# A change to a kernel

A Trainium2 kernel in raw Bass. Each change is traced through the code before it is run; then its result is given, and at the end why.

## The inputs

From the reference program:

~~~python
D_MODEL = 2048
BATCH = 1
SEQ = 512
DEPTH = 1
CHUNK = 64
N_PREV_CHUNKS = 8
BAND = (N_PREV_CHUNKS + 1) * CHUNK
ATTN_HEADS = 8
ATTN_HEAD_DIM = 128
ATTN_WIDTH = ATTN_HEADS * ATTN_HEAD_DIM
REL_CLIP = 128
SSM_WIDTH = D_MODEL // 2
SSM_GROUP = 16
SSM_GROUPS = SSM_WIDTH // SSM_GROUP
SSM_STATE = 64
DT_MIN = 0.001
DT_MAX = 0.1
IN_SPLITS = (ATTN_WIDTH, 2 * ATTN_WIDTH, 3 * ATTN_WIDTH, 3 * ATTN_WIDTH + SSM_WIDTH,
             3 * ATTN_WIDTH + SSM_WIDTH + D_MODEL)
IN_WIDTH = 3 * ATTN_WIDTH + SSM_WIDTH + 2 * D_MODEL
PEER_HEADS = 8
PEER_NKEYS = 128
PEER_EXPERTS = PEER_NKEYS * PEER_NKEYS
PEER_HALF = 128
PEER_QDIM = 2 * PEER_HALF
PEER_TOPK = 16
PEER_BLOCK = 128
PLE_DIM = 256
LN_EPS = 1e-5
kernel_name = "hybrid_chunk_attn_s5_peer_deepnorm"
~~~

The reference program's inputs, by name, type and shape:

~~~text
x: float32 [1, 512, 2048]
p: float32 [1, 1, 512, 256]
ln_in_g: float32 [2048]
ln_in_b: float32 [2048]
w_in: float32 [1, 2048, 8192]
attn_rel_bias: float32 [1, 8, 257]
ssm_lam_re: float32 [1, 64, 64]
ssm_lam_im: float32 [1, 64, 64]
ssm_log_dt: float32 [1, 64]
ssm_b_re: float32 [1, 64, 64, 16]
ssm_b_im: float32 [1, 64, 64, 16]
ssm_c_re: float32 [1, 64, 16, 64]
ssm_c_im: float32 [1, 64, 16, 64]
ssm_d: float32 [1, 64, 16]
w_ssm_glu: float32 [1, 1024, 1024]
w_attn_up: float32 [1, 1024, 2048]
w_ssm_up: float32 [1, 1024, 2048]
w_mix_out: float32 [1, 2048, 2048]
ln1_g: float32 [1, 2048]
ln1_b: float32 [1, 2048]
w_peer_q: float32 [1, 2048, 2048]
peer_sub_keys: float32 [1, 8, 2, 128, 128]
peer_u: float32 [1, 16384, 2048]
peer_v: float32 [1, 16384, 2048]
ple_w_in: float32 [1, 256, 2048]
ple_norm_g: float32 [1, 2048]
ple_w_gate: float32 [1, 2048, 2048]
ln2_g: float32 [1, 2048]
ln2_b: float32 [1, 2048]
~~~

## The kernel

This version passes the check below. Parts that the changes do not touch are left out, as marked.

~~~python
import concourse.bass as bass
import numpy as np
from concourse import mybir
F32 = mybir.dt.float32
F32R = mybir.dt.float32r
U32 = mybir.dt.uint32
ALU = mybir.AluOpType
ACT = mybir.ActivationFunctionType
AX = mybir.AxisListType
P = 128
S = 512
D = 2048
TT = S // P
DC = D // P
HEADS, DH = 8, 128
W2 = 1024
WC = W2 // P
GROUPS, GCH, ST = 64, 16, 64
LC = 8
NC = S // LC
# ... lines 21 to 23 left out
RH, NK, TOPK = 8, 128, 16
# ... lines 25 to 29 left out
SD = TD * P
SB_EARLY = HEADS
PAIRS = SB // 2
LAST_ORDER = ((0, 0), (0, 1), (1, 0), (1, 1), (0, 2), (1, 2))
PICKS = RH * TOPK
TURN_BANKS = 7
# ... lines 36 to 41 stand in the diff
ALPHA = 2.0 ** 0.25
SCALE = DH ** -0.5
SL = 2048
HALF = SL // 2
N_IN = 64
N_GLU = 4
N_UP = 16
N_OUT, N_Q, N_GATE = 16, 16, 16
N_U, N_V = 128, 128
AT_GLU = N_IN
AT_UP = AT_GLU + N_GLU
AT_OUT = AT_UP + N_UP
AT_Q = AT_OUT + N_OUT
# ... lines 55 to 59 left out
BLK_UP = BLK_GLU + 2 * N_GLU
BLK_OUT = BLK_UP + 2 * N_UP
BLK_Q = BLK_OUT + N_OUT
# ... lines 63 to 67 left out
EV_Q = BLK_OUT - BLK_GLU
# ... lines 69 to 92 left out
        last = eng.scalar_tensor_tensor(o_im, ta, -1.0, tb, ALU.mult, ALU.subtract)
    else:
        last = eng.tensor_tensor(o_im, ta, tb, ALU.add)
    eng.drain()
    return last
def build_trunk(nc, x, p_t, vecs, weights, band_ext, lam_re, lam_im, log_dt, b_in, c_in, d_skip,
# ... lines 99 to 105 left out
    def sb(name, shape, at, dt=F32):
# ... lines 107 to 110 left out
    whi = [sb(f"whi{i}", [P, SL], ring_at + 16 * kb + 8 * kb * i, F32R) for i in range(2)]
# ... lines 112 to 115 left out
    y_attn = sb("y_attn", [P, WC, S], c_at)
    y_ssm = sb("y_ssm", [P, WC, S], c_at + 16 * kb)
# ... lines 118 to 142 left out
    y_cs = w("y_cs", [P, LC, NC], 28)
# ... lines 144 to 168 left out
    ya_hi = sb("ya_hi", [P, WC, S], a_at, F32R)
    ya_lo = sb("ya_lo", [P, WC, S], a_at + 16 * kb, F32R)
    y2_hi = sb("y2_hi", [P, WC, S], a_at + 32 * kb, F32R)
    y2_lo = sb("y2_lo", [P, WC, S], a_at + 48 * kb, F32R)
    res = sb("res", [P, TT, D], a_at)
    emb = sb("emb", [P, TT, D], a_at + 32 * kb)
    ys_hi = w("ys_hi", [P, WC, S], 0, F32R)
    ys_lo = w("ys_lo", [P, WC, S], 16, F32R)
# ... lines 177 to 185 left out
    p_sb = w("p_sb", [P, 2, S], 64)
# ... lines 187 to 228 left out
    def block_sb(name, at, dt=F32):
# ... lines 230 to 234 left out
    p_hi = [block_sb(f"p_hi{k}", at[0], F32R) for k, at in enumerate(prod_at)]
    p_lo = [block_sb(f"p_lo{k}", at[1], F32R) for k, at in enumerate(prod_at)]
    p_sum = [block_sb(f"p_sum{k}", at[1]) for k, at in enumerate(prod_at)]
    t_at = [a_at + 48 * kb, a_at, a_at + 16 * kb, a_at + 32 * kb]
    t_hi = [sb(f"t_hi{n}", [P, WC, HN], at, F32R) for n, at in enumerate(t_at)]
    t_lo = [sb(f"t_lo{n}", [P, WC, HN], at + 8 * kb, F32R) for n, at in enumerate(t_at)]
    t_sum = [sb(f"t_sum{n}", [P, WC, HN], at + 8 * kb) for n, at in enumerate(t_at)]
# ... lines 242 to 258 left out
    ps = [nc.alloc_psum_tensor(f"bank{i}", [P, S], F32) for i in range(8)]
    ps_p, ps_s, ps_t, ps_x, ps_y = ps[0:2], ps[2:4], ps[4:6], ps[6], ps[7]
    ps_u = ps[2:4]
    out_banks = [ps[4:8], ps[0:4]]
    gate_banks = [[ps[b] for b in (2, 3, 6, 7)], [ps[b] for b in (0, 1, 4, 5)]]
# ... lines 264 to 269 stand in the diff
    res_d = dram("res_d", [TT, P, D])
    h12_d = dram("h12_d", [2, P, WC, HN])
    gate_d = dram("gate_d", [2 * DC, P, S])
    u_d = dram("u_d", [P, LC, NC])
    k_d = dram("k_d", [GCH, CB_G, (2 * LC - 1) * GCH])
# ... lines 275 to 278 left out
    band_d = dram("band_d", [HEADS, P, 2 * P])
    y_d = dram("y_d", [P, CB_G, NC])
    sem = {}
    def sm(name):
        sem[name] = nc.alloc_semaphore(name)
        return sem[name]
    raw_landed = [sm("raw_landed0"), sm("raw_landed1")]
    hi_made, lo_made, blk_done, evac = sm("hi_made"), sm("lo_made"), sm("blk_done"), sm("evac")
# ... lines 287 to 295 left out
    turn_hi, turn_lo, h0_stored = sm("turn_hi"), sm("turn_lo"), sm("h0_stored")
# ... lines 297 to 301 left out
    bu_done, h_filled, scanned, y_done = sm("bu_done"), sm("h_filled"), sm("scanned"), sm("y_done")
    y_made, y_stored, y_landed = sm("y_made"), sm("y_stored"), sm("y_landed")
    qkv_made, v_turned, v_made = sm("qkv_made"), sm("v_turned"), sm("v_made")
    sc_done, max_made, exp_made, prob_made = sm("sc_done"), sm("max_made"), sm("exp_made"), sm("prob_made")
    pt_done, pt_made, pv_done = sm("pt_done"), sm("pt_made"), sm("pv_done")
    g_stored = [sm("g_stored0"), sm("g_stored1")]
    band_laid = sm("band_laid")
    split_hi_made, split_lo_made, glu_made = sm("split_hi_made"), sm("split_lo_made"), sm("glu_made")
    gates_landed = [sm("gates_landed0"), sm("gates_landed1")]
    sig_made, merged, res_landed = sm("sig_made"), sm("merged"), sm("res_landed")
    mt_turned, mt_used = sm("mt_turned"), sm("mt_used")
    tile_done, out_added, gate_read, gate_used = sm("tile_done"), sm("out_added"), sm("gate_read"), sm("gate_used")
    ple_landed, ln1_landed, pw_done, pw_evac = sm("ple_landed"), sm("ln1_landed"), sm("pw_done"), sm("pw_evac")
    keys_landed, emb_g_landed = sm("keys_landed"), sm("emb_g_landed")
    sq_made, ms_ready, rms_ready = sm("sq_made"), sm("ms_ready"), sm("rms_ready")
    picks_made, exps_made, places_made = sm("picks_made"), sm("exps_made"), sm("places_made")
    zeros_made, zeros_laid = sm("zeros_made"), sm("zeros_laid")
    gate_placed = [sm(f"gate_placed{t}") for t in range(TD)]
# ... lines 320 to 323 left out
    branch_made = sm("branch_made")
# ... lines 325 to 353 left out
    with block:
# ... lines 355 to 359 left out
        def _(sp):
            def load_slab(n, slot):
                sp.wait_ge(lo_made, 2 * n + 1)
                sp.dma_start(raw[slot][:, :], weights[bass.ds(n, 1), :, :].rearrange("a p n -> (a p) n")
                             ).then_inc(raw_landed[slot], 16)
# ... lines 365 to 383 left out
            with sp.Fori(0, HEADS) as i:
# ... lines 385 to 387 left out
                for b in range(8):
# ... lines 389 to 391 left out
                    if b == 1:
                        sp.wait_ge(max_made, TT * i + 1)
                        bias = band_d[bass.ds(i, 1)].rearrange("a p n -> (a p) n")
                        sp.dma_start(band[:, 0:192], bias[:, 0:192]).then_inc(band_landed, 16)
                        sp.dma_start(band[64:P, 192:256], bias[64:P, 192:256]).then_inc(band_landed, 16)
                    if b == 2:
                        sp.wait_ge(u_stored, 16 * (i + 1))
                        for s in range(LC):
                            sp.dma_start(u_sc[GCH * s:GCH * (s + 1), :, :],
                                         u_d.rearrange("(g c) s n -> s c g n", c=GCH)[s]).then_inc(u_landed, 16)
                    if b == 4:
                        sp.wait_ge(k_zeroed, 33)
                        sp.wait_ge(k_stored, 32 * (i + 1) + 16)
                        for s in range(LC):
                            sp.dma_start(toep[GCH * s:GCH * (s + 1), :, :],
                                         k_d[:, :, (LC - 1 - s) * GCH:(LC - 1 - s) * GCH + P]
                                         ).then_inc(toep_landed, 16)
                    if b == 7:
                        sp.wait_ge(y_stored, 16 * (i + 1))
                        for g in range(CB_G):
                            sp.dma_start(y_cs[GCH * g:GCH * (g + 1), :, :],
                                         y_d.rearrange("(s c) g n -> g c s n", c=GCH)[g]).then_inc(y_landed, 16)
            def row(j):
                return vecs[j:j + 1, :].rearrange("a d -> (a d)").partition_broadcast(P)
            with sp.Fori(AT_GLU // 2 + 1, AT_UP // 2) as j:
                for s in range(2):
                    load_slab(2 * j + s, s)
            with sp.Fori(AT_UP // 2, AT_OUT // 2) as j:
                for s in range(2):
                    load_slab(2 * j + s, s)
            def load_wide(at, i):
                sp.wait_ge(lo_made, 2 * (at + i) + 1)
# ... lines 424 to 434 stand in the diff
            sp.dma_start(ln_b[:, :], row(3)).then_inc(ln1_landed, 16)
            sp.dma_start(pw_sb[:, :, :], ple_w).then_inc(ple_landed, 16)
            sp.dma_start(p_sb[:, :, :], p_t).then_inc(ple_landed, 16)
            for i in range(N_OUT - 4, N_OUT):
                load_wide(AT_OUT, i)
# ... lines 440 to 443 left out
            sp.wait_ge(pw_evac, 16)
            sp.dma_start(emb_g[:, :], row(4)).then_inc(emb_g_landed, 16)
            sp.dma_start(keys[:, :, :], keys_t).then_inc(keys_landed, 16)
            with sp.Fori(AT_Q // 2 + 1, AT_GATE // 2) as j:
# ... lines 448 to 452 left out
            for j in range(N_GATE // 2):
# ... lines 454 to 458 left out
                for z in range(4):
                    sp.dma_start(gates_d[bass.ds(4 * j + z, 1)].rearrange("a b p t -> p (a b) t"),
                                 zeros[:, :].unsqueeze(1).to_broadcast([P, 4, SD])).then_inc(zeros_laid, 16)
            saves = ([(res_d[t], res[:, t, :], res_stored) for t in range(TT)]
                     + [(h12_d[n], tile[:, 0:WC, HN:].bitcast(F32), h12_stored) for n, tile in enumerate((h1_hi, h1_lo))])
# ... lines 464 to 487 left out
            for n, tile in enumerate((h1_hi, h1_lo)):
                sp.dma_start(tile[:, 0:WC, HN:].bitcast(F32), h12_d[n]).then_inc(h12_back, 16)
# ... lines 490 to 509 left out
            for t in range(TT):
                load_late(4 + t)
                sp.dma_start(res[:, t, :], res_d[t]).then_inc(res_back, 16)
# ... lines 513 to 552 left out
            for nth, t in enumerate(LN2_ORDER):
                sp.wait_ge(h_ready, 2 * TT - pool_count(2) + nth + 1)
                sp.dma_start(out[t * P:(t + 1) * P, :], res[:, t, :]).then_inc(out_stored, 16)
            sp.wait_ge(out_stored, 16 * TT)
            sp.wait_ge(h0_stored, 16 * TT)
        @block.gpsimd
        def _(pool):
# ... lines 560 to 602 left out
            def low_part(j, slot):
                for half in range(2):
                    part = slice(half * HALF, (half + 1) * HALF)
                    pool.wait_ge(hi_made, 4 * j + 2 * slot + half + 1)
                    pool.tensor_tensor(wlo[slot][:, part], raw[slot][:, part],
                                       whi[slot][:, part].bitcast(F32), ALU.subtract).then_inc(lo_made, 1)
# ... lines 609 to 691 left out
        def _(act):
            copy = ACT.Copy
# ... lines 694 to 703 left out
            def turned_hi(t):
                for g in range(4):
                    act.wait_ge(turned, 4 * t + g + 1)
                    act.activation(h1_hi[:, 4 * g:4 * g + 4, t * P:(t + 1) * P],
                                   turn_bank(t, g)[:, :].rearrange("p (c t) -> p c t", c=4), copy).then_inc(turn_hi, 1)
            act.wait_ge(k_zeroed, 1)
            for q in (0, CB_Q):
                act.dma_start(k_d[:, q:q + CB_Q, 0:(LC - 1) * GCH], k_tab[0:GCH, :, 0:(LC - 1) * GCH]
# ... lines 712 to 714 left out
            def first_hi(slot, half):
                act.wait_ge(raw_landed[slot], 16)
                part = slice(half * HALF, (half + 1) * HALF)
                act.activation(whi[slot][:, part], raw[slot][:, part], copy).then_inc(hi_made, 1)
            for t in range(TT):
                std_of(0, t)
                act.wait_ge(rstd_ready, t + 1)
                for part in (slice(0, D),) if t < TD else (slice(512 * n, 512 * (n + 1)) for n in range(4)):
                    act.activation(xt[:, t, part], xt[:, t, part], copy, scale=rstd[:, t:t + 1]).then_inc(x_normed, 1)
                if t == 2:
                    act.wait_ge(b_turned, 1)
                    act.activation(b_cols[:, :], ps[0][:, 0:DC], copy).then_inc(b_cols_made, 1)
                if t == 1:
                    for half in range(2):
                        first_hi(0, half)
            act.wait_ge(b_cols_made, 1)
            for c in range(DC):
                act.wait_ge(x_turned, c + 1)
                act.activation(h0_hi[:, c, :], ps[1 + c % TURN_BANKS][:, :], ACT.Identity, bias=b_cols[:, c:c + 1]
                               ).then_inc(h0_rounded, 1)
                if c in (5, 9):
                    first_hi(1, c // 9)
# ... lines 737 to 743 stand in the diff
                    act.wait_ge(raw_landed[slot], 16 * (4 * i + nxt // 2 + 1))
                    act.wait_ge(blk_done, 8 * i + b + 1)
                    for half in range(2):
                        cols = slice(half * HALF, (half + 1) * HALF)
                        act.activation(whi[slot][:, cols], raw[slot][:, cols], copy).then_inc(hi_made, 1)
                def wait_block(b):
                    act.wait_ge(blk_done, 8 * i + b + 2)
                def step(b):
                    split_next(b)
                    wait_block(b)
                def store_gate(j):
                    act.wait_ge(g_stored[j % 2], 16 * (2 * i + j // 2 + 1))
                    act.activation(g_out[j % 2][:, :], ps_p[j % 2][:, :], copy)
                    act.drain()
                    act.dma_start(gate_d[bass.ds(4 * i + j, 1)].rearrange("a p n -> (a p) n"),
                                  g_out[j % 2][:, :]).then_inc(g_stored[j % 2], 16)
# ... lines 760 to 764 left out
                def s5_out():
                    act.wait_ge(y_done, i + 1)
                    act.activation(y_sc[:, :, :], ps_x[:, :].rearrange("p (g n) -> p g n", n=NC), copy)
                    act.drain()
                    act.dma_start(y_d, y_sc[:, :, :]).then_inc(y_stored, 16)
                if not begins:
                    split_next(0)
                wait_block(0)
                act.wait_ge(bb_made, 1)
                act.activation(u_cs[:, :, :], ps_p[0][:, :].rearrange("p (c s) -> p s c", s=LC), copy)
# ... lines 775 to 777 left out
                act.activation(q_h[:, :], ps_p[1][:, :], copy).then_inc(qkv_made, 1)
# ... lines 779 to 786 left out
                step(2)
                if begins:
                    input_map()
                act.activation(k_h[:, :], ps_p[0][:, :], copy).then_inc(qkv_made, 1)
                act.wait_ge(k_made, i + 1)
                for r in range(2):
                    act.dma_start(k_d[:, r::2, (LC - 1) * GCH:], k_tab[GCH * r:GCH * (r + 1), :, :]
                                  ).then_inc(k_stored, 16)
                act.wait_ge(bu_done, i + 1)
                act.activation(h_st[:, :, :, 1:], ps_s[0][:, :].rearrange("p (r q n) -> p r q n", r=2, q=CB_Q),
                               copy).then_inc(h_filled, 1)
                step(3)
                act.activation(v_h[:, :], ps_p[1][:, :], copy).then_inc(qkv_made, 1)
                step(4)
                store_gate(0)
                split_next(5)
# ... lines 803 to 805 left out
                store_gate(1)
                act.wait_ge(v_turned, i + 1)
                act.activation(v_keys[:, :, :], ps_t[0][:, :].rearrange("p (k n) -> p k n", k=TT),
                               copy).then_inc(v_made, 1)
                split_next(6)
                exps(2)
                exps(3)
                s5_out()
                wait_block(6)
                store_gate(2)
                for t in range(TT):
                    act.wait_ge(pt_done, TT * i + t + 1)
# ... lines 818 to 840 stand in the diff
                act.wait_ge(used_sem, used)
                for half in range(2):
                    part = slice(half * HALF, (half + 1) * HALF)
                    act.activation(whi[slot][:, part], raw[slot][:, part], copy).then_inc(hi_made, 1)
            with act.Fori(0, N_GLU // 2) as j:
                for s in range(2):
                    m = 4 * j + 2 * s
                    next_hi(AT_GLU, j, s, blk_done, BLK_GLU + m)
                    act.wait_ge(glu_made, m + 1)
                    for half in range(2):
                        act.wait_ge(blk_done, BLK_GLU + m + half + 1)
                        act.activation(glu_s[half][:, :], ps_p[half][:, :], ACT.Sigmoid).then_inc(evac, 1)
            def load_gates(d, k):
# ... lines 854 to 860 stand in the diff
                    d = 2 * j + s
                    next_hi(AT_UP, j, s, blk_done, BLK_UP + 2 * d)
                    act.wait_ge(merged, d + 1)
                    if not (last and s == 1):
                        load_gates(d + 1, (s + 1) % 2)
                    act.wait_ge(gates_landed[s], 32 * (j + 1))
                    act.activation(gates[s][:, :, :], gates[s][:, :, :], ACT.Sigmoid).then_inc(sig_made, 1)
# ... lines 868 to 877 stand in the diff
                        o = 2 * j + s
                        next_hi(AT_Q, j, s, blk_done, BLK_Q + o)
                        act.wait_ge(blk_done, BLK_Q + o + 1)
                        act.wait_ge(mt_turned, o + 1)
# ... lines 882 to 894 stand in the diff
            for t in range(TD):
                normalise_1(t)
            for q in range(2):
                embedding_out(q)
            normalise_1(TD)
# ... lines 900 to 903 left out
            def squares(o):
                act.drain()
                act.activation(junk[:, :], emb[:, :, :].rearrange("p t d -> p (t d)")[:, bass.ds(o * 1024, 1024)],
                               ACT.Square, accum_out=sq_sum[:, bass.ds(o, 1)]).then_inc(sq_made, 1)
# ... lines 908 to 911 left out
            def gates_of(g):
                act.wait_ge(blk_done, BLK_GATE + 4 * g + 4)
# ... lines 914 to 916 left out
            for o in range(N_GATE):
                next_hi(AT_GATE, o // 2, o % 2, blk_done, BLK_GATE + o)
# ... lines 919 to 921 left out
            def expert_hi(slot, landed):
                act.wait_ge(raw_landed[slot], 16 * landed)
                for half in range(2):
                    part = slice(half * HALF, (half + 1) * HALF)
                    act.activation(whi[slot][:, part], raw[slot][:, part], copy).then_inc(hi_made, 1)
# ... lines 927 to 933 left out
            def expert_out(j, s, blk, banks):
                act.wait_ge(blk_done, blk + 1)
                act.wait_ge(mt_turned, N_Q + 2)
                act.wait_ge(act_stored[s % 2], 32 * (2 * j + s // 2) + 16)
                act.activation(mt[s % 2][:, :], banks[s % 2][:, :], ACT.Gelu_apprx_tanh).then_inc(evac, 1)
                store_acts(j, s)
            def experts(j, lasts=False):
                for s in range(4):
# ... lines 942 to 944 left out
                    else:
                        act.wait_ge(blk_done, BLK_U + e)
# ... lines 947 to 949 left out
                    if lasts and s < 2:
                        for n in ((2, 1), (3, 0))[s]:
                            act.wait_ge(t_summed, {2: 1, 1: 2, 3: 3, 0: 4}[n])
                            act.activation(t_hi[n][:, :, :], t_sum[n][:, :, :], copy).then_inc(t_rounded, 1)
            def round_product(k, of):
                act.activation(p_hi[k][:, :], of, copy).then_inc(prod_hi, 1)
# ... lines 956 to 964 left out
            def first_products():
                act.wait_ge(blk_done, BLK_U + U_PLAIN - 1)
# ... lines 967 to 970 left out
            def block_out(i, g, h):
                act.wait_ge(outs_added, 14 * g + 7 * h + (21, 20)[i])
                act.wait_ge(act_stored[i], 32 * (U_PLAIN // 2 + 2 * g + h) + 16)
                act.activation(mt[i][:, :], (c_1, c_2)[i][:, :], ACT.Gelu_apprx_tanh).then_inc(e_made, 1)
                store_acts(U_PLAIN // 4 + g, 2 * h + i)
            def fast_pair(g, h, begins=False, ends=False, lays=True):
# ... lines 977 to 982 left out
                act.activation(x1[:, :], bank[0][:, 0:HN], copy).then_inc(x1_made, 1)
                if begins:
                    act.wait_ge(t_made, 4)
                    act.activation(h1_hi[:, 0:WC, HN:], t_hi[0][:, :, :], copy)
                    act.activation(h1_lo[:, 0:WC, HN:], t_lo[0][:, :, :], copy).then_inc(t1_moved, 1)
# ... lines 988 to 1012 left out
            act.wait_ge(blk_done, BLK_U + U_PLAIN)
# ... lines 1014 to 1027 left out
            with act.Fori(0, U_LATE // 4) as j:
                for s in range(4):
                    n = 4 * j + s
                    act.wait_ge(blk_done, BLK_U + U_PLAIN + n)
                    expert_hi((s + 1) % 2, RAW_LATE + 2 * j + (s + 1) // 2 + 1)
                    expert_out(j + SB - U_LATE // 4, s, BLK_U + U_PLAIN + n, ps_p)
            def expert_pair(J, nxt, last):
                for m in range(7 if last else 8):
                    slot = (m + 1) % 2
                    act.wait_ge(raw_landed[slot], 16 * (RAW_V + 4 * J + (m + 1) // 2 + 1))
                    act.wait_ge(v_done, TD * (8 * J + m) + 1)
                    for half in range(2):
                        part = slice(half * HALF, (half + 1) * HALF)
                        act.activation(whi[slot][:, part], raw[slot][:, part], copy).then_inc(hi_made, 1)
                    if last:
                        continue
                    for b in ((0, 1) if m == 0 else (m + 1,) if m < 7 else ()):
                        act.wait_ge(ew_mul, 8 * J + b + 1)
                        act.activation(ew_hi[nxt][b // 4][:, b % 4, :], ew[:, b % 4, :], copy).then_inc(ew_hi_made, 1)
# ... lines 1047 to 1055 left out
        def _(pe):
            def block_of(bank, slot, n, rhs_hi, rhs_lo, chunk_ready=None, by_dve=None):
                if by_dve is not None:
                    pe.wait_ge(dve_lo_made, by_dve + 1)
                for half in range(2):
                    if by_dve is None:
                        pe.wait_ge(lo_made, 2 * n + half + 4)
# ... lines 1063 to 1070 left out
                last.then_inc(blk_done, 1)
# ... lines 1072 to 1083 left out
            def merged_ready(c):
                if c == 0:
                    pe.wait_ge(merged, DC - 2 + 1)
                elif c >= DC - 2:
                    pe.wait_ge(merged, c + 2)
            def wide_group(at, g, banks, left_hi, left_lo, ready=None, by_tile=False):
                for i in range(4):
                    pe.wait_ge(lo_made, 2 * (at + 4 * g + i) + 5)
                    hi, lo = (tile[i % 2][:, :].rearrange("p (s c n) -> p c s n", s=4, c=4) for tile in (whi, wlo))
# ... lines 1093 to 1098 left out
                    if by_tile and i == 3:
                        for t in range(TT):
                            for c in range(4):
                                last = chunk(t, c)
                            last.then_inc(tile_done if t < TD else blk_done, 1)
                    else:
# ... lines 1105 to 1109 left out
                        last.then_inc(blk_done, 1)
# ... lines 1111 to 1114 left out
            def first_block():
# ... lines 1116 to 1127 left out
                last.then_inc(blk_done, 1)
            pe.wait_ge(ident_made, 1)
            for t in range(TT):
                if t == 1:
                    pe.wait_ge(b_rows_landed, 16)
                    pe.transpose(ps[0][:, 0:DC], b_rows[:, :], ident[0:DC, 0:DC]).then_inc(b_turned, 1)
# ... lines 1134 to 1139 left out
            def head(i, begins, follows):
# ... lines 1141 to 1201 left out
                last.then_inc(y_done, 1)
# ... lines 1203 to 1215 left out
                last.then_inc(pv_done, 1)
                if follows:
                    blk(8)
            head(0, True, True)
            with pe.Fori(1, HEADS - 1) as i:
                head(i, False, True)
            head(HEADS - 1, False, False)
            def two_blocks(n, slot, blk, rhs, pieces=False):
                for half in range(2):
                    pe.wait_ge(lo_made, 2 * n + half + 4)
                    pe.wait_ge(evac, blk - BLK_GLU + half + 1)
# ... lines 1227 to 1245 stand in the diff
            for g in range(4):
                pe.wait_ge(out_added, 4 * g + 4)
                if g == 1:
                    pe.wait_ge(evac, EV_Q + 2)
                wide_group(AT_OUT, g, out_banks[g % 2], m_hi, m_lo, merged_ready if g == 0 else None, g == 3)
            pe.wait_ge(out_added, 8 + 12)
# ... lines 1252 to 1261 stand in the diff
                    turn(PLE_TURNS.index(q))
            def query(o, s, ready=None):
                pe.wait_ge(evac, EV_Q + o + 1)
                block_of(ps_p[s], s, AT_Q + o, h1_hi, h1_lo, ready)
            def key_scores(o, s):
# ... lines 1267 to 1269 left out
                for t in range(TT):
                    last = pe.matmul(ps_t[s][:, t * P:(t + 1) * P], mt[s][:, t * P:(t + 1) * P],
                                     keys[:, bass.ds(o, 1), :].rearrange("p a n -> p (a n)"), start=True, stop=True)
                last.then_inc(mt_turned, 1)
            query(0, 0, turned_ready)
            with pe.Fori(0, DC // 2 - 1) as j:
# ... lines 1276 to 1282 left out
            pe.wait_ge(pw_evac, 16)
            with pe.Fori(0, 2) as j:
# ... lines 1285 to 1298 left out
            def product(region, k, right):
                hi, lo = right
# ... lines 1301 to 1337 left out
            def expert_pair(J, now, last):
                pe.wait_ge(ew_made, 8 * (J + 1) + 1)
                for c in range(4):
# ... lines 1341 to 1343 left out
                    for k, t in LAST_ORDER if last and c == 3 else in_turn:
# ... lines 1345 to 1349 left out
                        hi, lo = ew_hi[now][k], ew_lo[now][k]
                        for b in range(4):
                            rows = slice(t * P, (t + 1) * P)
                            part = slice(b * 512, (b + 1) * 512)
# ... lines 1354 to 1364 left out
        def _(dve):
            def tt(o, a, b, op):
                return dve.tensor_tensor(o, a, b, op)
# ... lines 1368 to 1387 left out
            def turned_lo():
                for t in range(TT):
                    for g in range(4):
                        dve.wait_ge(turn_hi, 4 * t + g + 1)
                        part = slice(4 * g, 4 * g + 4), slice(t * P, (t + 1) * P)
                        tt(h1_lo[:, part[0], part[1]], turn_bank(t, g)[:, :].rearrange("p (c t) -> p c t", c=4),
                           h1_hi[:, part[0], part[1]].bitcast(F32), ALU.subtract).then_inc(turn_lo, 1)
# ... lines 1395 to 1452 left out
            for c in range(DC):
                dve.wait_ge(h0_rounded, c + 1)
                stt(h0_lo[:, c, :], ps[1 + c % TURN_BANKS][:, :], b_cols[:, c:c + 1], h0_hi[:, c, :].bitcast(F32), ALU.add,
                    ALU.subtract).then_inc(h0_made, 1)
# ... lines 1457 to 1475 left out
            with dve.Fori(0, HEADS) as i:
                dve.wait_ge(pv_done, i + 1)
# ... lines 1478 to 1527 left out
                for r in range(2):
                    rows = slice(ST * r, ST * (r + 1))
# ... lines 1530 to 1554 left out
                                      ALU.mult).then_inc(prob_made, 1)
                bias_and_max(0)
                bias_and_max(1)
                divide(0)
                divide(1)
                bias_and_max(2)
# ... lines 1561 to 1571 stand in the diff
                return tt(lo, src, hi.bitcast(F32), ALU.subtract)
            with dve.Fori(0, WC // 2) as j:
                for s in range(2):
                    m = 2 * j + s
                    dve.wait_ge(evac, m + 3)
                    at = bass.ds(m, 1)
                    y3 = glu_y[:, :].unsqueeze(1)
                    tt(y3, y_ssm[:, at, :], glu_s[s][:, :].unsqueeze(1), ALU.mult)
                    dve.drain()
                    split(y3, y2_hi[:, at, :], y2_lo[:, at, :]).then_inc(glu_made, 1)
                    dve.drain()
            with dve.Fori(0, DC // 2) as j:
                for s in range(2):
                    d = 2 * j + s
                    dve.wait_ge(sig_made, d + 1)
                    dve.wait_ge(blk_done, BLK_UP + 2 * d + 1)
                    tt(up_a[:, :], ps_p[0][:, :], gates[s][:, 0, :], ALU.mult).then_inc(evac, 1)
                    dve.wait_ge(blk_done, BLK_UP + 2 * d + 2)
                    tt(up_s[:, :], ps_p[1][:, :], gates[s][:, 1, :], ALU.mult).then_inc(evac, 1)
                    dve.drain()
                    tt(up_m[:, :], up_a[:, :], up_s[:, :], ALU.add)
                    dve.drain()
# ... lines 1594 to 1602 stand in the diff
                part = res[:, t, 512 * g:512 * (g + 1)]
                dve.scalar_tensor_tensor(part, part, ALPHA, out_banks[g % 2][t][:, :], ALU.mult,
                                         ALU.add).then_inc(out_added, 1)
            for g in range(3):
                dve.wait_ge(blk_done, BLK_OUT + 4 * g + 4)
                for t in range(TT):
                    out_tile(g, t)
                dve.drain()
                for t in range(TT):
                    quarter(res, t, g)
            for t in range(TT):
                if t < TD:
                    dve.wait_ge(tile_done, t + 1)
                else:
                    dve.wait_ge(blk_done, BLK_OUT + N_OUT)
                out_tile(3, t)
                dve.drain()
                quarter(res, t, 3)
# ... lines 1621 to 1624 left out
                if t == 2:
                    dve.wait_ge(ln1_landed, 32)
                    gain(res, ln_g, 1, 0)
            bias(res, ln_b, 0)
            scale(1, TD)
            for t in range(1, TT):
                gain(res, ln_g, 1, t)
                bias(res, ln_b, t)
# ... lines 1633 to 1650 left out
            def best_keys(first, end):
                with dve.Fori(first, end) as j:
                    for s in range(2):
# ... lines 1654 to 1658 left out
                        at = bass.ds(o, 1)
# ... lines 1660 to 1677 left out
            def embed(g, t):
                dve.wait_ge(gate_read, 8 + 4 * g + t + 1)
                at, add = bass.ds(g * 512, 512), emb_add[:, :, :].rearrange("p t n -> p (t n)").unsqueeze(1)
                tt(add, gate_s[t][:, :].unsqueeze(1), emb[:, t:t + 1, at], ALU.mult).then_inc(gate_used, 1)
# ... lines 1682 to 1684 left out
            def head_picks(j, embed):
# ... lines 1686 to 1698 left out
                at = bass.ds(j * TOPK, TOPK)
# ... lines 1700 to 1716 left out
            with dve.Fori(0, RH) as j:
                at, one, two = bass.ds(j * TOPK, TOPK), bass.ds(2 * j, 1), bass.ds(2 * j + 1, 1)
# ... lines 1719 to 1753 left out
            def weighted_lo(nxt, p):
                hi, lo = ew_hi[nxt][p // 4], ew_lo[nxt][p // 4]
                tt(lo[:, p % 4, :], ew[:, p % 4, :], hi[:, p % 4, :].bitcast(F32), ALU.subtract).then_inc(ew_made, 1)
            def low_part_of(n, slot):
                dve.wait_ge(hi_made, HI_LATE + 2 * n + 2)
                tt(wlo[slot][:, :], raw[slot][:, :], whi[slot][:, :].bitcast(F32), ALU.subtract).then_inc(dve_lo_made, 1)
# ... lines 1760 to 1788 left out
            tt(s_1, s_1, b_11[1], ALU.subtract).then_inc(t_summed, 1)
            dve.drain()
            for nth, n in enumerate((2, 1, 3, 0)):
                dve.wait_ge(t_rounded, nth + 1)
                tt(t_lo[n][:, :, :], t_sum[n][:, :, :], t_hi[n][:, :, :].bitcast(F32), ALU.subtract).then_inc(t_made, 1)
            HI_ORDER = (0, 2, 1, 3, 4, 5, 6)
            def product_lo(k, g, h):
# ... lines 1796 to 1799 left out
                tt(p_lo[k][:, :], of, p_hi[k][:, :].bitcast(F32), ALU.subtract).then_inc(prod_lo, 1)
            def sums_2_1(g, h):
# ... lines 1802 to 1805 left out
                tt(p_sum[2][:, :], a11, a21, ALU.subtract).then_inc(summed, 1)
                dve.drain()
                tt(p_sum[1][:, :], a22, p_sum[2][:, :], ALU.subtract).then_inc(summed, 1)
                dve.drain()
            def sums_3_6(g, h):
# ... lines 1811 to 1813 left out
                tt(a21, a12, p_sum[1][:, :], ALU.subtract).then_inc(summed, 1)
# ... lines 1815 to 1857 left out
            dve.wait_ge(blk_done, BLK_U + U_PLAIN - 1)
# ... lines 1859 to 1863 left out
            dve.wait_ge(blk_done, BLK_U + U_PLAIN)
# ... lines 1865 to 1882 left out
            def evacuate(J, c, t, done):
                dve.wait_ge(v_done, TD * (8 * J + 2 * c) + done + 1)
                part = res[:, t, c * 512:(c + 1) * 512]
                tt(part, part, ps[4 * ((c + 1) % 2) + t][:, :], ALU.add).then_inc(v_added, 1)
            def pick_weights(J):
                dve.wait_ge(act_landed, 128 * (J + 1))
                at = slice(8 * J, 8 * J + 8) if isinstance(J, int) else bass.ds(8 * J, 8)
# ... lines 1890 to 1927 left out
            J = PAIRS - 1
# ... lines 1929 to 2015 left out
~~~

## The check

Each version is built for the chip and then run in the instruction-level simulator with its race detector on. The run must end, and the outputs must be finite and agree with the reference within bounds. A version can fail by a data race, a semaphore race, a deadlock, NaN or inf, wrong values, a read of memory that it has not written, or a refusal by the build. The simulator fills memory that was never written with NaN and refuses most reads of bytes that still belong to an earlier tile.

## Change 1, to the kernel above

~~~diff
--- before.py
+++ after.py
@@ -36,6 +36,7 @@
 PLE_TURNS = (7, 11, 13, 14)
 ROWS = 4
 PLE = 256
+GLU_ORDER = (0, 4, 5, 1, 6, 7, 2, 3)
 LN2_ORDER = (TD,) + tuple(range(TD))
 POOL_TILES = ((), (), ())
 EPS = 1e-5
@@ -264,6 +265,8 @@
     def turn_bank(t, g):
         return ps[(4 * t + g) % 6]
     ps_pt = [ps_t[0], ps_t[1], ps_s[0], ps_s[1]]
+    def ple_bank(q):
+        return ps[4 + q % 4] if q < 8 else ps[6 + q % 2]
     def dram(name, shape):
         return nc.dram_tensor(name, shape, F32, kind="Internal").ap()
     h0_d = dram("h0_d", [TT, P, D])
@@ -424,11 +427,11 @@
                 sp.dma_start(raw[i % 2][:, :].rearrange("p (s n) -> p s n", s=4),
                              weights[at + i // 4 * 4:at + i // 4 * 4 + 4, :, i % 4 * 512:(i % 4 + 1) * 512
                                      ].rearrange("s p n -> p s n")).then_inc(raw_landed[i % 2], 16)
-            for i in range(2):
+            for i in range(3):
                 load_wide(AT_OUT, i)
             sp.wait_ge(merged, DC + 1)
             sp.dma_start(b_ln_in[:, :], row(1)).then_inc(ln_in_landed, 16)
-            for i in range(2, N_OUT - 4):
+            for i in range(3, N_OUT - 4):
                 load_wide(AT_OUT, i)
             sp.wait_ge(h_ready, TT)
             sp.dma_start(ln_g[:, :], row(2)).then_inc(ln1_landed, 16)
@@ -737,7 +740,9 @@
             act.wait_ge(x_normed, TD + 4)
             for t in range(TT):
                 act.dma_start(h0_d[t], xt[:, t, :]).then_inc(h0_stored, 16)
-            def head(i, begins):
+            def ssm_hi(c):
+                act.activation(ys_hi[:, c, :], y_ssm[:, c, :], copy).then_inc(split_hi_made, 1)
+            def head(i, begins, ends=False):
                 def split_next(b):
                     nxt = b + 1
                     slot = nxt % 2
@@ -818,23 +823,40 @@
                     act.activation(prob_t[:, 0:t + 1, t * P:(t + 1) * P],
                                    ps_pt[t][:, 0:(t + 1) * P].rearrange("p (k n) -> p k n", n=P),
                                    copy).then_inc(pt_made, 1)
-                step(7)
-                store_gate(3)
-                act.wait_ge(y_landed, 128 * (i + 1))
-                act.wait_ge(h0_stored, 16 * TT)
-                act.activation(y_ssm[:, bass.ds(i, 1), :].rearrange("p o (c s) -> p (o s) c", s=LC),
-                               y_cs[:, :, :], ACT.Gelu_apprx_tanh).then_inc(branch_made, 1)
-                act.wait_ge(pv_done, i + 2)
+                def ssm_gelu():
+                    act.wait_ge(y_landed, 128 * (i + 1))
+                    act.wait_ge(h0_stored, 16 * TT)
+                    act.activation(y_ssm[:, bass.ds(i, 1), :].rearrange("p o (c s) -> p (o s) c", s=LC),
+                                   y_cs[:, :, :], ACT.Gelu_apprx_tanh).then_inc(branch_made, 1)
+                if ends:
+                    split_next(7)
+                    for c in GLU_ORDER[0:2]:
+                        ssm_hi(c)
+                    ssm_gelu()
+                    act.drain()
+                    for c in GLU_ORDER[2:4]:
+                        ssm_hi(c)
+                    wait_block(7)
+                    store_gate(3)
+                    for c in GLU_ORDER[4:7]:
+                        ssm_hi(c)
+                    act.wait_ge(pv_done, i + 2)
+                    ssm_hi(GLU_ORDER[7])
+                else:
+                    step(7)
+                    store_gate(3)
+                    ssm_gelu()
+                    act.wait_ge(pv_done, i + 2)
                 act.activation(y_attn[:, bass.ds(i, 1), :], ps_y[:, :].unsqueeze(1), copy).then_inc(branch_made, 1)
             head(0, True)
-            with act.Fori(1, HEADS) as i:
+            with act.Fori(1, HEADS - 1) as i:
                 head(i, False)
+            head(HEADS - 1, False, True)
             act.wait_ge(g_stored[0], 16 * (2 * HEADS + 1))
             act.wait_ge(g_stored[1], 16 * (2 * HEADS + 1))
             act.wait_ge(branch_made, 2 * HEADS)
-            for hi, y in ((ys_hi, y_ssm), (ya_hi, y_attn)):
-                for c in range(0, WC, 2):
-                    act.activation(hi[:, c:c + 2, :], y[:, c:c + 2, :], copy).then_inc(split_hi_made, 1)
+            for c in range(0, WC, 2):
+                act.activation(ya_hi[:, c:c + 2, :], y_attn[:, c:c + 2, :], copy).then_inc(split_hi_made, 1)
             def next_hi(at, j, s, used_sem, used):
                 slot = (s + 1) % 2
                 act.wait_ge(raw_landed[slot], 16 * (at // 2 + j + 1 + s))
@@ -854,7 +876,7 @@
                 for h in range(2):
                     act.dma_start(gates[k][:, h, :], gate_d[bass.ds(d + DC * h, 1)].rearrange("a p n -> (a p) n")
                                   ).then_inc(gates_landed[k], 16)
-            act.wait_ge(split_lo_made, WC)
+            act.wait_ge(split_lo_made, WC + WC // 2)
             load_gates(0, 0)
             def up_pair(j, last):
                 for s in range(2):
@@ -868,10 +890,6 @@
             with act.Fori(0, DC // 2 - 1) as j:
                 up_pair(j, False)
             up_pair(DC // 2 - 1, True)
-            act.wait_ge(blk_done, BLK_OUT)
-            act.wait_ge(h0_stored, 16 * TT)
-            for t in range(TT):
-                act.dma_start(res[:, t, :], h0_d[t]).then_inc(res_landed, 16)
             def queries(start, end, more=None):
                 with act.Fori(start, end) as j:
                     for s in range(2):
@@ -882,13 +900,18 @@
                         act.activation(mt[s][:, :], ps_p[s][:, :], copy).then_inc(evac, 1)
                         if more is not None:
                             more(o)
-            with act.Fori(0, N_OUT // 2) as j:
+            for s in range(2):
+                next_hi(AT_OUT, 0, s, blk_done, BLK_OUT + s)
+                act.wait_ge(h0_stored, 16 * TT)
+                for t in (2 * s, 2 * s + 1):
+                    act.dma_start(res[:, t, :], h0_d[t]).then_inc(res_landed, 16)
+            with act.Fori(1, N_OUT // 2) as j:
                 for s in range(2):
                     next_hi(AT_OUT, j, s, blk_done, BLK_OUT + 2 * j + s)
             def embedding_out(q):
                 t, c = q // 4, q % 4
                 act.wait_ge(pw_done, q + 1)
-                act.activation(emb[:, t, c * 512:(c + 1) * 512], ps[6 + q % 2][:, :], copy).then_inc(pw_evac, 1)
+                act.activation(emb[:, t, c * 512:(c + 1) * 512], ple_bank(q)[:, :], copy).then_inc(pw_evac, 1)
             def normalise_1(t):
                 std_of(1, t)
                 normalise(res, 1, t)
@@ -1227,19 +1250,19 @@
                     if not pieces and half == 1:
                         pe.wait_ge(glu_made, WC + 1)
                     hi, lo = rhs[half]
-                    for c in range(WC):
-                        if pieces and c % 2 == 0:
-                            pe.wait_ge(split_lo_made, c // 2 + 1)
+                    for n_th, c in enumerate(GLU_ORDER if pieces else range(WC)):
+                        if pieces:
+                            pe.wait_ge(split_lo_made, n_th + 1)
                         part = slice(half * HALF + c * P, half * HALF + (c + 1) * P)
-                        pe.matmul(ps_p[half][:, :], whi[slot][:, part], hi[:, c, :], start=c == 0, stop=False)
+                        pe.matmul(ps_p[half][:, :], whi[slot][:, part], hi[:, c, :], start=n_th == 0, stop=False)
                         pe.matmul(ps_p[half][:, :], whi[slot][:, part], lo[:, c, :], start=False, stop=False)
                         last = pe.matmul(ps_p[half][:, :], wlo[slot][:, part], hi[:, c, :], start=False,
-                                         stop=c == WC - 1)
+                                         stop=n_th == WC - 1)
                     last.then_inc(blk_done, 1)
             with pe.Fori(0, N_GLU // 2) as j:
                 for s in range(2):
                     two_blocks(AT_GLU + 2 * j + s, s, BLK_GLU + 4 * j + 2 * s, [(ys_hi, ys_lo)] * 2, True)
-            pe.wait_ge(split_lo_made, WC)
+            pe.wait_ge(split_lo_made, WC + WC // 2)
             with pe.Fori(0, DC // 2) as j:
                 for s in range(2):
                     two_blocks(AT_UP + 2 * j + s, s, BLK_UP + 4 * j + 2 * s, [(ya_hi, ya_lo), (y2_hi, y2_lo)])
@@ -1252,10 +1275,10 @@
             pe.wait_ge(ple_landed, 32)
             for q in range(16):
                 t, c = q // 4, q % 4
-                if q >= 2:
-                    pe.wait_ge(pw_evac, q - 1)
+                if q >= 4:
+                    pe.wait_ge(pw_evac, q - 3 if q < 8 else q - 1)
                 for k in range(2):
-                    last = pe.matmul(ps[6 + q % 2][:, :], p_sb[:, k, t * P:(t + 1) * P],
+                    last = pe.matmul(ple_bank(q)[:, :], p_sb[:, k, t * P:(t + 1) * P],
                                      pw_sb[:, k, c * 512:(c + 1) * 512], start=k == 0, stop=k == 1)
                 last.then_inc(pw_done, 1)
                 if q in PLE_TURNS:
@@ -1561,11 +1584,20 @@
                 bias_and_max(3)
                 divide(2)
                 divide(3)
-            for n, (y, hi, lo) in enumerate(((y_ssm, ys_hi, ys_lo), (y_attn, ya_hi, ya_lo))):
-                for c in range(0, WC, 2):
-                    dve.wait_ge(split_hi_made, n * WC // 2 + c // 2 + 1)
-                    tt(lo[:, c:c + 2, :], y[:, c:c + 2, :], hi[:, c:c + 2, :].bitcast(F32),
-                       ALU.subtract).then_inc(split_lo_made, 1)
+            dve.wait_ge(y_done, HEADS)
+            for n_th, c in enumerate(GLU_ORDER):
+                if c == 5:
+                    dve.wait_ge(y_landed, 128 * HEADS)
+                elif c in (1, 2):
+                    dve.wait_ge(g_stored[c - 1], 16 * (2 * HEADS + 1))
+                elif c == 6:
+                    dve.wait_ge(branch_made, 2 * HEADS - 1)
+                dve.wait_ge(split_hi_made, n_th + 1)
+                tt(ys_lo[:, c, :], y_ssm[:, c, :], ys_hi[:, c, :].bitcast(F32), ALU.subtract).then_inc(split_lo_made, 1)
+            for n_th in range(WC // 2):
+                at = slice(2 * n_th, 2 * n_th + 2)
+                dve.wait_ge(split_hi_made, WC + n_th + 1)
+                tt(ya_lo[:, at, :], y_attn[:, at, :], ya_hi[:, at, :].bitcast(F32), ALU.subtract).then_inc(split_lo_made, 1)
             def split(src, hi, lo):
                 dve.tensor_copy(hi, src)
                 dve.drain()
@@ -1594,9 +1626,9 @@
                     at = bass.ds(d, 1)
                     split(up_m[:, :].unsqueeze(1), m_hi[:, at, :], m_lo[:, at, :]).then_inc(merged, 1)
                     dve.drain()
-            dve.wait_ge(res_landed, 16 * TT)
             dve.wait_ge(ln_in_landed, 32)
             for t in range(TT):
+                dve.wait_ge(res_landed, 32 * (t // 2 + 1))
                 bias(res, b_ln_in, t)
             dve.drain()
             def out_tile(g, t):
~~~

### Trace

**Step 1, the hunks in order.**
- Constant `GLU_ORDER`, a permutation of 0..7.
- `ple_bank(q)`: ps[4..7] for q < 8, ps[6], ps[7] after.
- SP: three `load_wide` before the `merged` wait instead of two.
- ACT `head`: new `ssm_hi` and an `ends` branch; eight one-chunk writes of `ys_hi`, `split_hi_made`.
- ACT: head 7 unrolled; `ya_hi` alone stays in the later split, four increments.
- ACT: `load_gates(0, 0)` waits `split_lo_made` 12.
- ACT: the `res` loads move from before the OUT loop to between its first two `next_hi`; `res_landed`.
- ACT: `embedding_out` reads `ple_bank(q)`.
- PE: GLU contraction in `GLU_ORDER`, `split_lo_made` by chunk; 12 before UP.
- PE: PLE banks and `pw_evac` counts.
- DVE: `ys_lo` by chunk with waits on `y_done`, `y_landed`, `g_stored`, `branch_made`.
- DVE: `res_landed` waited for as 32, 32, 64, 64 instead of 64 once.

**Step 2, SP loads.** `load_wide(84, 2)` waits `lo_made` 2*86+1 = 173. PE waits for 2n+half+4 for slab n, so the base is 3, and 173 means both halves of slab 84 are made. Its `whi` half comes from `next_hi(AT_UP, 7, 1, ...)`, which waits `raw_landed[0]` 16*43, slab 84's load. Nothing there needs SP's later `merged` 17. Raw slot 0 is refilled after both of its readers.

**Step 3, ACT head 7, waits.** Does unrolling lose a wait? `split_next(7)` waits `raw_landed[0]` 16*33 (slab 64 is the 33rd in slot 0) and `blk_done` 64, as before. `ssm_gelu` keeps `y_landed` 1024 and `h0_stored` 64. SP stores `y_cs` after `y_stored` 128, which `s5_out` supplies earlier on ACT. Waiting for `y_landed` before block 7 closes no cycle, since PE's blocks use `lo_made`, already fed by `split_next(7)`.

**Step 4, `ys_hi` contents.** Chunks 0 and 4 of `y_ssm` came from heads 0 and 4, with many `act.drain()` since. Chunk 7 is sixth in the order, after `ssm_gelu()` and `act.drain()`. Each write covers 2 KiB at 2c KiB of the work area. Which temporaries lie in 0..16 KiB is left out, so no claim is made about those overlaps.

**Step 5, `ys_lo`.** `y_cs` is 8*64*4 = 2 KiB at 28 KiB, exactly `ys_lo` chunk 6 (16+12). Its DVE write waits `branch_made` 15: 14 from seven heads plus the last gelu, which reads `y_cs`. The gate stores count 16 at base plus two per head on each semaphore, so 16*17 is the full total. The other tenants of 16..32 KiB are unseen. DVE's `split_hi_made` n_th+1 follows ACT's order exactly; the `ya` part waits 9..12, and ACT makes 8+4 = 12.

**Step 6, GLU on PE.** Could PE overwrite ps_p[0] too early? Its first matmul waits `split_lo_made` 1, hence `ssm_hi(0)`, which follows `store_gate(2)` and its drain. For ps_p[1], half 0 has consumed all eight counts, so the chunk-7-position `ssm_hi` and `store_gate(3)` are past. `start=n_th == 0` and `stop=n_th == WC - 1` mark the true first and last matmuls. The 12 before UP covers all `ya_lo`.

**Step 7, PLE banks.** `out_added` carries a base of 8 (g = 2 waits 12 for group 0), so 20 frees ps[4:8] after group 2. For q = 4 the wait is `pw_evac` 1, q 0 in bank 4; q = 7 waits 4, q 3 in bank 7; q = 8 waits 7, q 6 in bank 6; q = 9 waits 8, q 7; q = 15 waits 14, q 13. `turn_bank` reaches banks 4 and 5 first at tile 1, after q = 11, where `pw_evac` 10 has covered q 4 and q 5. The q < 8 waits are weaker than the old ones, so no new cycle arises.

**Step 8, the `res` loads, space.** The removed waits were `blk_done` BLK_OUT and `h0_stored`. `next_hi(AT_OUT, 0, 0, blk_done, BLK_OUT + s)` waits BLK_OUT for s = 0, when every UP block has read `ya_hi`/`ya_lo` under `res`. `h0_stored` is kept. `next_hi` asks `raw_landed[1]` 16*43, then `raw_landed[0]` 16*44, the load that Step 2 moved up. The second call waits for `blk_done` BLK_OUT+1, the first OUT block; its `out_added` 4 is under the base and it never needs `res`, so there is no deadlock.

**Step 9, `res_landed`.** ACT issues `res[:, 0]` and `res[:, 1]`, then after `next_hi(AT_OUT, 0, 1, ...)` `res[:, 2]` and `res[:, 3]`, every one `.then_inc(res_landed, 16)`. DVE now does `dve.wait_ge(res_landed, 32 * (t // 2 + 1))`. Can the 32 come from other than loads 0 and 1? It would be closed by something making loads 2 and 3 start only after 0 and 1 land. Between them ACT waits `raw_landed[0]`, `blk_done` BLK_OUT+1 and `h0_stored`. None follows `res_landed`: the first OUT block reads `m_hi`, `m_lo` and slab 84, and its banks are free on the base count.

The order of issue on ACT's queue is no help. The Trainium skill's DMA page states that completion is not FIFO per issuing engine, and that two DMAs in flight on one semaphore can fill a count meant for the earlier one. So 32 may be 16 from load 0 and 16 from load 2, or partial counts of all four, while `bias(res, b_ln_in, 1)` reads unfinished `res[:, 1]`. The old single wait for 64 named the full total and had no such choice. The DVE wait on `ln_in_landed` 32 belongs to other DMAs and orders nothing here.

**Step 10, the rest.** The later waits on t = 2, 3 ask for 64, the full total. Load 2's start depends on a block of 48 matmuls, so loads 0 and 1 will usually land first in time. That is timing, not an ordering.

**Step 11, forecast.** Head, GLU and PLE counts close on the printed lines, apart from the unseen work-area layout. The open fault is `res_landed` at 32, which increments of loads 2 and 3 can meet as well as those of loads 0 and 1. The race detector should report this as a semaphore race; the possible early read of `res` is its consequence. Finite, right values would still be likely on the simulated timing, so the detector's report is expected first.

Verdict before the run: it fails with a semaphore race (chance of passing: 14 in 100).

### Result

The version failed with a semaphore race.

~~~text
SemaphoreRace: DVE (I-12932) waits for semaphore $177 res_landed >= 32, which can be met by Activation (I-4288) (incremented it to 16), Activation (I-4289) (incremented it to 32) and also by Activation (I-4295) (incremented it to 48), Activation (I-4296) (incremented it to 64): on hardware the wait may pass after either.
~~~

## Trying a fix

Step 9 found this fault: I-4288 and I-4289 are the loads of `res[:, 0]` and `res[:, 1]`, I-4295 and I-4296 those of `res[:, 2]` and `res[:, 3]`. ACT must wait for 32 before the second pair, ordering its increments after those that DVE counts.

~~~diff
--- before.py
+++ after.py
@@ -904,4 +904,6 @@
                 next_hi(AT_OUT, 0, s, blk_done, BLK_OUT + s)
                 act.wait_ge(h0_stored, 16 * TT)
+                if s == 1:
+                    act.wait_ge(res_landed, 32)
                 for t in (2 * s, 2 * s + 1):
                     act.dma_start(res[:, t, :], h0_d[t]).then_inc(res_landed, 16)
~~~

At ACT's new wait only the first two loads have been issued, so 32 means both landed; the later increments follow them. The loads already issued need nothing later from ACT, so the wait closes no cycle, and the total stays 64. The split pairs and moved loads remain. The remaining risk is a second fault hidden behind this report, such as an overlap of `ys_hi` or `ys_lo` with work-area tiles on left-out lines. Chance of passing: 86 in 100.

The patched version passed the check.

The run confirms that the check passes with the added wait; the patched version was not run on a chip. The patch cures the fault with more order than needed: ACT stands at `act.wait_ge(res_landed, 32)`, so the second pair of loads no longer overlaps the first in flight. The try's "must" is too strong: a second semaphore for the second pair, with DVE waiting for 32 on each, would also leave no choice and needs no such wait on ACT. The early loads and split DVE waits stay. The other hunks passed only together; no run tested one alone.

## Why change 1 failed

The deciding rule is on the Trainium skill's DMA page: completion is not FIFO per issuing engine, and two DMAs in flight on one semaphore can fill a count meant for the earlier. A chip could therefore let `bias` add to a `res` tile still being loaded; not run.

The trace in hindsight. The forecast was right. Step 9 decided it, by asking what else could supply the 32 and finding nothing between the two pairs that follows `res_landed`. The "48 matmuls" of Step 10 rests on left-out lines, since the body of `chunk` is not printed; nothing depends on that number. Step 1 places the `res` loads wrongly: only loads 0 and 1 stand between the first two `next_hi`, and loads 2 and 3 follow the second, as Step 9 has it. Step 3 names the wrong feeder: `split_next(7)` makes slab 64, and block 7 uses slab 63, made by `split_next(6)`; SP also loads `y_cs` from `y_d` there and does not store it. Its conclusion that no cycle closes is borne out by the patched run. Steps 4 and 5 left the work-area tenants open. The patched version keeps that layout, and its pass settles the doubt for the simulator. The failing run shows no output values, so Step 11's right values under the simulated timing stay unconfirmed for that version.

To carry over. When a wait asks for only part of what several DMAs add to one semaphore, check each increment that it does not count: it must be ordered after the wait, or after the increments that the wait counts. If it is ordered after neither, the count does not say which DMAs landed.
